# A change to a kernel

A Trainium2 kernel in Tile. Each change is traced through the code before it is run; then its result is given, and at the end why.

## The inputs

From the reference program:

~~~python
D_MODEL = 1024
BATCH = 1
SEQ = 256
DEPTH = 2
GRID_W = 64
CTX_LEN = 256
D_FF = 2816
N_MOD = 9
N_BRANCH = 3
FOURIER_GROUPS = 4
FOURIER_CH = 64
RET_HEADS = 6
RET_QK = 32
RET_V = 64
RET_CHUNK = 128
DIFF_HEADS = 6
DIFF_QK = 32
DIFF_V = 64
Q_BLOCK = 128
ROPE_BASE = 10000.0
EPS = 1e-6
F_W = FOURIER_GROUPS * FOURIER_CH
RET_QW = RET_HEADS * RET_QK
RET_VW = RET_HEADS * RET_V
DIFF_QW = DIFF_HEADS * 2 * DIFF_QK
DIFF_VW = DIFF_HEADS * DIFF_V
D_IN = F_W + 2 * RET_QW + 2 * RET_VW + 2 * DIFF_QW + DIFF_VW + N_BRANCH * D_MODEL
kernel_name = "hybrid_fourier_retention_diffattn_dit"
_drawn_inputs = setup_inputs
def setup_inputs(seed: int = 0) -> dict:
    key = jax.random.key(seed)
    ks = jax.random.split(key, 20)
    f32 = jnp.float32
    def nrm(k, shape, scale):
        return jax.random.normal(k, shape, f32) * scale
    base_logit = jnp.log(2.0 ** (5.0 + jnp.arange(RET_HEADS, dtype=f32)) - 1.0)
    return {
        "x": nrm(ks[0], (BATCH, SEQ, D_MODEL), 1.0),
        "c": nrm(ks[1], (BATCH, D_MODEL), 1.0),
        "ctx": nrm(ks[2], (BATCH, CTX_LEN, D_MODEL), 1.0),
        "c_ctx": nrm(ks[3], (D_MODEL,), 1.0),
        "w_ada": nrm(ks[4], (DEPTH, D_MODEL, N_MOD * D_MODEL), 0.5 * D_MODEL ** -0.5),
        "b_ada": nrm(ks[5], (DEPTH, N_MOD * D_MODEL), 0.02),
        "norm_g": 1.0 + nrm(ks[6], (DEPTH, 3, D_MODEL), 0.02),
        "ffn_w1": nrm(ks[7], (DEPTH, 2, D_MODEL, D_FF), D_MODEL ** -0.5),
        "ffn_w3": nrm(ks[8], (DEPTH, 2, D_MODEL, D_FF), D_MODEL ** -0.5),
        "ffn_w2": nrm(ks[9], (DEPTH, 2, D_FF, D_MODEL), D_FF ** -0.5),
        "w_in": nrm(ks[10], (DEPTH, D_MODEL, D_IN), D_MODEL ** -0.5),
        "ret_decay_logit": base_logit + nrm(ks[11], (DEPTH, 2, RET_HEADS), 0.01),
        "diff_lambda": nrm(ks[12], (DEPTH, 4, DIFF_QK), 0.1),
        "diff_subln": 1.0 + nrm(ks[13], (DEPTH, DIFF_V), 0.02),
        "w_branch_f": nrm(ks[14], (DEPTH, F_W, D_MODEL), F_W ** -0.5),
        "w_branch_r": nrm(ks[15], (DEPTH, RET_VW, D_MODEL), RET_VW ** -0.5),
        "w_branch_d": nrm(ks[16], (DEPTH, DIFF_VW, D_MODEL), DIFF_VW ** -0.5),
        "w_out": nrm(ks[17], (DEPTH, D_MODEL, D_MODEL), D_MODEL ** -0.5),
        "final_g": 1.0 + nrm(ks[18], (D_MODEL,), 0.02),
    }
def setup_inputs(seed=0):
    import zlib
    import numpy as np
    out = dict(_drawn_inputs(seed))
    spreads = {}
    factors = {'norm_g': 5.538, 'diff_subln': 26.972, 'final_g': 8.547}
    for name, (base, spread) in spreads.items():
        noise = np.random.default_rng([zlib.crc32(name.encode()), seed]).standard_normal(out[name].shape)
        drawn = base * np.exp(spread * noise) if base else spread * noise
        out[name] = jnp.asarray(drawn.astype(out[name].dtype))
    for name, factor in factors.items():
        out[name] = (out[name] * factor).astype(out[name].dtype)
    return out
~~~

## The kernel

This version passes the check below. Parts that the changes do not touch are left out, as marked.

~~~python
import math
from contextlib import ExitStack, contextmanager
from itertools import zip_longest
import numpy as np
import concourse.bass as bass
import concourse.tile as tile
from concourse import mybir
from concourse._compat import with_exitstack
F32 = mybir.dt.float32
F32R = mybir.dt.float32r
AF = mybir.ActivationFunctionType
ALU = mybir.AluOpType
AX = mybir.AxisListType
P = 128
D = 1024
KD = D // P
L = 256
NTOK = 2 * L
DEPTH = 2
DFF = 2816
KF = DFF // P
NMOD = 9
# ... lines 23 to 25 left out
DV = 64
EPS = 1e-6
SCALE = QK ** -0.5
O_F, O_RQ, O_RK, O_RV, O_RG, O_DQ, O_DK, O_DV, O_GT = 0, 256, 448, 640, 1024, 1408, 1792, 2176, 2560
# ... lines 30 to 67 left out
def dit_kernel(ctx: ExitStack, tc: tile.TileContext, I: dict, out: bass.AP):
    nc = tc.nc
    v, s, te, gp, sy = nc.vector, nc.scalar, nc.tensor, nc.gpsimd, nc.sync
    const = ctx.enter_context(tc.tile_pool(name="const", bufs=1))
# ... lines 72 to 89 left out
    def psum(name):
        return ps.tile([P, 2, 512], F32, tag="ps", name=name)
    def psum_bg(name):
        return ps.tile([P, 2, 512], F32, tag="psf", name=name)
# ... lines 94 to 108 left out
    ident = cload("k_ident", [P, P])
# ... lines 110 to 121 left out
    ones32 = const.tile([P, 32], F32, name="ones32")
# ... lines 123 to 129 left out
    cs = const.tile([P, KD, 2], F32, name="cs")
    ng = colT[:, 16:64].rearrange("p (l n k) -> p l n k", l=2, n=3)
    fg = colT[:, 64:72]
    modT, biasT = [], []
    for l in range(DEPTH):
        modT.append(const.tile([P, NMOD, KD, 2], F32, name=f"modT{l}"))
        biasT.append(const.tile([P, NMOD * KD], F32, name=f"biasT{l}"))
    amod = [const.tile([P, 3, KD, 2], F32, name=f"amod{l}") for l in range(DEPTH)]
    gmod = [const.tile([P, 3, KD, 2], F32, name=f"gmod{l}") for l in range(DEPTH)]
    def load_bias(l):
        br = sm.tile([P, L], F32, tag="sq", name=f"brow{l}")[0:72, 0:P]
        sy.dma_start(br, I["b_ada"][l].rearrange("(k p) -> k p", p=P))
        def turned():
            pb = psum_bg(f"pb{l}")
            te.transpose(pb[:, 0, 0:72], br, ident[0:72, 0:72])
            v.tensor_copy(biasT[l], pb[:, 0, 0:72])
        return turned
    def modulated(l, m):
        if m % 3 == 1:
            n = m // 3
            v.scalar_tensor_tensor(amod[l][:, n], modT[l][:, m], 1.0, ng[:, l, n].unsqueeze(2).to_broadcast([P, KD, 2]),
                                   op0=ALU.add, op1=ALU.mult)
        if m in (2, 5, 8):
            v.tensor_scalar_mul(gmod[l][:, (2, 8, 5).index(m)], modT[l][:, m], 0.5)
    def ada_first(q, c32):
        ws = []
        for k in range(0, KD, 2):
            ws.append(last_wada if q == 3 and k == KD - 2 else
                      xi.tile([P, 2, 2, L], F32, tag="wada", name="wada", bufs=15))
            for m in range(2):
                sy.dma_start(ws[-1][:, :, m], rowsof(I["w_ada"][0], k, 2, m * D + q * L, L))
        yield
        pa = psum_bg(f"pa{q}")
        for k in range(KD):
            for m in range(2):
                for b in range(2):
                    r = 32 * (2 * m + b)
                    te.matmul(pa[r:r + 32, 0, 0:P], c32[:, k, :], ws[k // 2][:, k % 2, m, b * P:(b + 1) * P],
                              start=(k == 0), stop=(k == KD - 1), tile_position=(0, r))
            if k % 2:
                yield
        mrow = qrow
        v.tensor_copy(mrow, pa[:, 0, 0:P])
        te.transpose(pa[:, 1, 0:P], mrow, ident)
        k2 = slice(2 * q, 2 * q + 2)
        v.tensor_tensor(modT[0][:, 0:2, k2], pa[:, 1, 0:P].rearrange("p (m b r) -> p m b r", m=2, b=2)[:, :, :, 0:2],
                        biasT[0][:, 0:16].rearrange("p (m k) -> p m k", m=2)[:, :, k2].unsqueeze(3)
                        .to_broadcast([P, 2, 2, 2]), ALU.add)
        v.scalar_tensor_tensor(amod[0][:, 0, k2], modT[0][:, 1, k2], 1.0,
                               ng[:, 0, 0, k2].unsqueeze(2).to_broadcast([P, 2, 2]), op0=ALU.add, op1=ALU.mult)
        yield
    def ada_load(l, m, k):
# ... lines 182 to 199 stand in the diff
                    for _ in pieces:
                        pass
                else:
                    made.append(pieces)
            yield
    def ada_end(l, m, acc, pool):
        yield
# ... lines 207 to 213 stand in the diff
        v.tensor_copy(mrow, pa[:, 0, :])
        yield
        for b in range(4):
            te.transpose(pa[:, 1, b * P:(b + 1) * P], mrow[:, b * P:(b + 1) * P], ident)
        yield
        v.tensor_tensor(modT[l][:, m].rearrange("p (h b) t -> p h b t", h=2),
# ... lines 220 to 250 stand in the diff
        while n > 0 and pending:
            try:
                next(pending[0])
                n -= 1
            except StopIteration:
                pending.pop(0)
    def weave(main, fill, share):
        due = 0.0
        live = True
        for _ in main:
            due += share
            while live and due >= 1:
                due -= 1
                live = next(fill, "end") != "end"
        for _ in fill:
# ... lines 266 to 274 left out
    def split(srcs, nk, n, own=None, eng=v):
# ... lines 276 to 281 left out
        split_act(hi, lo, raw, eng)
        return hi, lo
    def rowsof(w, k0, nk, c0, n):
        return w[k0 * P:(k0 + nk) * P, c0:c0 + n].rearrange("(k p) n -> p k n", p=P)
    def mm3(o, wt, k, c0, x, start, stop):
# ... lines 287 to 289 left out
        te.matmul(o, a, xh, start=start, stop=False)
        te.matmul(o, a, xl, start=False, stop=False)
        te.matmul(o, b, xh, start=False, stop=stop)
    def split_act(hi, lo, src, eng=v):
        s.copy(hi, src)
        eng.tensor_tensor(lo, src, hi.bitcast(F32), ALU.subtract)
# ... lines 296 to 300 left out
    class Stats:
        def __init__(self, name):
            self.name, self.n, self.more = name, [0, 0], []
            self.acc = sm.tile([P, NTOK], F32, tag="acc", name=f"acc_{name}", bufs=1)
        def add(self, k, t, apart=False):
            c = slice(t * L, (t + 1) * L)
            if self.n[t] == 0:
                s.activation(self.acc[:, c], X[0][:, k, c], AF.Square)
            else:
                sq = sm.tile([P, L], F32, tag="sq", name="sq")
                s.activation(sq, X[0][:, k, c], AF.Square)
                if apart:
                    self.more.append(sq)
                else:
                    v.tensor_tensor(self.acc[:, c], self.acc[:, c], sq, ALU.add)
            self.n[t] += 1
# ... lines 317 to 325 left out
    class Norm:
        def __init__(self, name, l, n, nt):
            self.name, self.l, self.n, self.nt = name, l, n, nt
            self.raw, self.shift = {}, 80 if name == "m0" else 0
# ... lines 330 to 356 left out
        def done(self):
            with tc.issue_after(self.last_act.ins), tc.issue_after(self.last_dve.ins):
                yield
    class Entry(Norm):
        def __init__(self, name, l, n, nt, weights, accs, early=False):
            super().__init__(name, l, n, nt)
            self.weights, self.gets, self.accs, self.early = weights, accs, [], early
# ... lines 364 to 387 left out
        def product(self, t, k):
# ... lines 389 to 394 left out
            for acc, chunks, (_, _, tiles) in zip(self.accs, self.chunks, self.gets):
                wt, k0, _ = chunks[k // 4]
# ... lines 397 to 432 left out
    def handover(product, residual, streams, st, entry):
        eng = mybir.EngineType
# ... lines 435 to 490 left out
        for _ in gen:
            pass
    def load(w, kt, c0, r0=0, places=None):
# ... lines 494 to 496 left out
    def to_residual(w, kt, x, nt, gate, st, pool, places, r0=0, entry=None, cgs=range(4)):
        for cg in cgs:
            if st is not None and cg == 3:
                chunks = load(w, kt, cg * 2 * P, r0, places(-(-kt // 4)))
                entry.prepare(pool)
                accs = {}
                def prod(t, d, a=0, b=KF):
                    c = slice(t * L, (t + 1) * L)
                    if a == 0:
                        accs[t, d] = (psum, psum_bg)[d]("py")[:, 0, 0:L]
# ... lines 507 to 510 left out
                def res(t, d):
                    residual(gate, 2 * cg + d, t, accs[t, d])
                    st.add(2 * cg + d, t, apart=(nt == L and d == 1))
                handover(prod, res, nt // L, st, entry)
            else:
                acc = psum("py")
                for k in range(0, kt, 4):
                    n = min(4, kt - k)
                    wt = split([rowsof(w, r0 + k, n, cg * 2 * P, 2 * P)], n, 2 * P)
                    for i in range(n):
                        for m in range(2):
                            mm3(acc[:, m, 0:nt], wt, i, m * P, (x[0][:, k + i, 0:nt], x[1][:, k + i, 0:nt]),
                                k + i == 0, k + i == kt - 1)
                    yield
                for t in range(nt // L):
                    for d in range(2):
                        residual(gate, 2 * cg + d, t, acc[:, d, t * L:(t + 1) * L])
                        if st is not None:
                            st.add(2 * cg + d, t)
    def ffn_entry(l, f, nt):
        return Entry(f"f{l}{f}", l, 2 * f, nt, lambda: [load(w[l, f], KD, 0) for w in (I["ffn_w1"], I["ffn_w3"])],
                     [(psum, "p1", 2), (psum_bg, "p3", 2)], early=(nt == L))
    class Unit:
# ... lines 534 to 540 stand in the diff
        want = 0.0
        def step():
            return next(steps, "end") != "end"
        def finish(everything=False):
            while made:
                if next(made[0], "end") == "end":
                    made.pop(0)
                if not everything:
                    return
        with tc.manual_schedule(engines={eng.PE, eng.DVE, eng.Activation}):
            for i in range(len(units) + 1):
# ... lines 552 to 559 stand in the diff
                while pi < min(len(units), i + 4):
                    while li < len(units) and (li <= pi or out + units[li].takes <= 3):
                        if units[li].load:
                            units[li].load()
                        out += units[li].takes
                        li += 1
                    units[pi].w = units[pi].prep()
                    out -= units[pi].gives
                    pi += 1
                if pi < len(units) and units[pi].first:
                    units[pi].first()
                for f in fills.get(i, ()):
                    f()
                finish()
                if prev:
                    for f in prev.end:
# ... lines 576 to 585 stand in the diff
            finish(True)
    class Forms:
        def __init__(self, norm, fp):
            hi, lo = norm.hi, norm.lo
            q = [[(x[:, 4 * c:4 * c + 4, 0:L], x[:, 4 * c:4 * c + 4, L:]) for x in (hi, lo)] for c in range(2)]
            (h11, h12), (l11, l12) = q[0]
            (h21, h22), (l21, l22) = q[1]
            z = [zone(i, F32R).rearrange("p (a k n) -> p a k n", a=3, k=4) for i in range(2)]
# ... lines 594 to 600 stand in the diff
                v.scalar_tensor_tensor(a, a, -1.0, b, op0=ALU.mult, op1=ALU.subtract)
            self.fills = {
                1: [lambda: whole(t[0], h11, l11), lambda: whole(t[1], h12, l12)],
                2: [lambda: whole(t[2], h22, l22), lambda: v.tensor_tensor(t[0], t[0], t[1], ALU.subtract),
                    lambda: v.tensor_tensor(t[1], t[2], t[1], ALU.subtract)],
                3: [lambda: split_act(z[0][:, 0], z[1][:, 0], t[0]), lambda: split_act(z[0][:, 2], z[1][:, 2], t[1])],
                4: [lambda: neg(t[0], t[2]), lambda: whole(t[1], h21, l21)],
                5: [lambda: split_act(z[0][:, 1], z[1][:, 1], t[0]), lambda: neg(t[0], t[1])],
                8: [lambda: split_act(h12, l12, t[0])]}
            self.b11, self.b21, self.b22, self.t4 = (h11, l11), (h21, l21), (h22, l22), (h12, l12)
            self.t1, self.t2, self.t3 = ((z[0][:, i], z[1][:, i]) for i in range(3))
            self.n = 0
        def places(self):
            return [x[:, 2 * NTOK:] for x in self.half] + [self.w1]
# ... lines 615 to 621 stand in the diff
                x[name] = load_raw([rowsof(w, 4 * i, 4, c0, 2 * P)], 4, 2 * P)
            return load
        def both(tag, first, second):
            t = x[tag] = fp.tile([P, 4, 2 * P], F32, tag=tag, name=tag, bufs=2)
            sy.dma_start(t, rowsof(first[0], 4 * first[1], 4, c0, 2 * P))
            gp.dma_start(t, rowsof(second[0], 4 * second[1], 4, c0, 2 * P), accum_op=ALU.add)
        def first_loads():
            both("s1", (wb, 0), (wb, 1))
            raw("a11", wa, 0)()
            both("s3", (wb, 0), (wa, 0))
        def whole(name):
            return lambda: split(x[name], 4, 2 * P)
        def summed(name, a, b):
            def add():
                x[name] = fm.sum_place()
                v.tensor_tensor(x[name], x[a], x[b], ALU.add)
            return add
        def part(bank, form, first=False):
            def mm(wt):
                if bank == "b" and first:
                    x["q1"], x["p5"], x["w1"] = fm.places()
                    pb, pac = psum("p1"), psum_bg("p3")
                    x["b"], x["c"], x["a"] = pb[:, 0], pac[:, 0], pac[:, 1]
                for k in range(4):
                    for m in range(2):
                        om, cm = x[bank][:, m * L:(m + 1) * L], slice(m * P, (m + 1) * P)
                        for n, (w, f) in enumerate(((0, 0), (0, 1), (1, 0))):
                            te.matmul(om, wt[w][:, k, cm], form[f][:, k], start=(first and k == m == n == 0),
                                      stop=(k == 3 and m == 1 and n == 2), skip_group_check=True)
            return mm
        def keep(place, bank):
            return lambda: s.copy(x[place], x[bank])
        def add(place, bank):
            return lambda: v.tensor_tensor(x[place], x[bank], x[place], ALU.add)
        def two(y):
            return y.rearrange("p (m n) -> p m n", m=2)
        def silu(h, place):
            def f():
                if h == 0:
                    x["gt"] = fp.tile([P, 2, NTOK], F32, tag="gt", name="gt")
                s.activation(x["gt"][:, :, h * L:(h + 1) * L], two(x[place]), AF.Silu)
            return f
        def gate(h, by):
            def f():
# ... lines 666 to 683 stand in the diff
        gate = gmod[l][:, f]
        with tc.tile_pool(name=f"ffn{l}{f}", bufs=1) as fp:
            g = {x: None for x in ("hi", "lo")}
            def places():
                for x in g:
                    g[x] = fp.tile([P, 8, NTOK], F32R, tag=f"g{x}", name=f"g{x}")
            def to(j):
                def done(gt):
                    if j == 0:
                        places()
                    split_act(g["hi"][:, 2 * j:2 * j + 2], g["lo"][:, 2 * j:2 * j + 2], gt)
                return done
            def chunk(w, r, n, c0, acc, start, stop, xs, **more):
                x = {}
                def load():
                    x["w"] = load_raw([rowsof(w, r, n, c0, 2 * P)], n, 2 * P)
                def mm(wt):
# ... lines 701 to 704 left out
                return Unit(mm, lambda: split(x["w"], n, 2 * P), load, 1, 1, **more)
            def ordinary(c):
                x = {}
                def acc(name):
                    def get():
                        if name not in x:
                            x[name] = {"p1": psum, "p3": psum_bg}[name](name)
                        return x[name]
                    return get
                def silu():
                    x["gt"] = fp.tile([P, 2, NTOK], F32, tag="gt", name="gt")
                    s.activation(x["gt"], x["p1"], AF.Silu)
                def gated():
                    v.tensor_tensor(x["gt"], x["gt"], x["p3"], ALU.mult)
# ... lines 719 to 725 stand in the diff
                            more.update(now=[gated], end=[lambda: to(c)(x["gt"])])
                        us.append(chunk(w, 4 * i, 4, c * 2 * P, acc(name), i == 0, i == 1,
                                        lambda i=i: (hhi, hlo, 4 * i), **more))
                return us
            late = []
            def down(cg, r0, kt, last, need):
# ... lines 732 to 738 stand in the diff
                        for d in range(2):
                            residual(gate, 2 * cg + d, t, x["py"][:, d, t * L:(t + 1) * L])
                def stats():
                    for t in range(2):
                        for d in range(2):
                            st.add(2 * cg + d, t)
                us = []
                for k in range(0, kt, 4):
                    n = min(4, kt - k)
                    more = {"cost": 0.22 * n}
                    if k + n == kt and need is None:
                        more.update(now=[added], end=[stats] if last else [])
                    us.append(chunk(w2, r0 + k, n, cg * 2 * P, acc, k == 0, k + n == kt,
# ... lines 752 to 758 stand in the diff
            gt = fp.tile([P, 2, NTOK], F32, tag="gt", name="gt")
            s.activation(gt, p1, AF.Silu)
# ... lines 761 to 777 stand in the diff
    def ffn(l, f, norm, mods, then):
        hhi, hlo = norm.hi, norm.lo
        w1, w3, w2 = I["ffn_w1"][l, f], I["ffn_w3"][l, f], I["ffn_w2"][l, f]
        st = Stats(f"f{l}{f}")
        with tc.tile_pool(name=f"ffn{l}{f}", bufs=1) as fp:
            def weights(n):
                return [tuple(fp.tile([P, 4, 2 * P], F32R, name=f"e{i}{x}") for x in ("hi", "lo")) for i in range(n)]
            pending[:] = [ada(mods, fp)]
            for g0, g1 in ((0, 6), (6, 11)):
                ghi, glo = (zone(i, F32R).rearrange("p (k n) -> p k n", k=12) for i in range(2))
                for g in range(g0, g1):
                    j = slice(2 * (g - g0), 2 * (g - g0) + 2)
                    gt = fp.tile([P, 2, L], F32, tag="gt", name="gt")
                    p1, p3 = norm.accs if g == 0 else (psum("p1"), psum_bg("p3"))
                    if g > 0:
                        for acc, w in ((p1, w1), (p3, w3)):
                            product(acc, load(w, KD, g * 2 * P), (hhi, hlo), L)
                            with norm.done():
                                background(1)
                        s.activation(gt, p1[:, :, 0:L], AF.Silu)
                        v.tensor_tensor(gt, gt, p3[:, :, 0:L], ALU.mult)
                    else:
                        norm.gated(gt)
                    split_act(ghi[:, j], glo[:, j], gt)
                run(to_residual(w2, 2 * (g1 - g0), (ghi, glo), L, gmod[l][:, f], st if g0 else None, fp, weights, 2 * g0, then))
# ... lines 803 to 808 left out
    def mixer_scalars(l):
        z = sm.tile([P, 12], F32, tag="z", name="z", bufs=1)
        sy.dma_start(z, I["ret_decay_logit"][l].rearrange("a h -> (a h)").unsqueeze(0).to_broadcast([P, 12]))
# ... lines 812 to 850 left out
    def in_weights(l, segs, c):
        runs = []
        for sg in segs:
            for c0, wd in sg:
                if runs and runs[-1][0] + runs[-1][1] == c0:
                    runs[-1][1] += wd
                else:
                    runs.append([c0, wd])
        return split([rowsof(I["w_in"][l], 4 * c, 4, c0, wd) for c0, wd in runs], 4, sum(wd for _, wd in runs))
    def mixer_entry(l):
        first = [[(O_RQ, P)], [(O_RK, P)]], [[(O_RQ + P, 64), (O_RK + P, 64)], [(O_DK, P)]]
        return Entry(f"m{l}", l, 1, NTOK, lambda: [[(in_weights(l, sg, c), 4 * c, 4) for c in range(2)] for sg in first],
                     [(psum, "pj", 2), (psum, "pj", 2)])
    def mixer(l, nq, entry, mods, then):
# ... lines 865 to 875 left out
        def drain():
            while later:
                later.pop(0)()
        def proj(segs, n, evac):
            acc = psum_bg("pj")
            for c in range(2):
# ... lines 882 to 884 left out
                    for j in range(len(segs)):
                        mm3(acc[:, j, 0:n], wt, k, j * P, hx(kk, n), kk == 0, kk == KD - 1)
                drain()
                if c == 0:
                    yield
            for j in range(len(segs)):
                evac(j, acc[:, j, 0:n])
            yield
        with tc.tile_pool(name=f"mx{l}", bufs=1) as mp:
            z0, z1 = zone(0), zone(1)
            def within(z, o, n, w):
# ... lines 896 to 902 stand in the diff
            mixed = [None, mp.tile([P, 4, nq], F32, name=f"mixB{l}") if shared else X[0][:, 0:4, L:NTOK]]
            ml = ExitStack()
            mq = ml.enter_context(tc.tile_pool(name=f"mq{l}", bufs=1))
            mt = ml.enter_context(tc.tile_pool(name=f"mt{l}", bufs=2))
            def roped(dst, a, n, which, parts):
                rt = mt.tile([P, 2, L], F32, tag="rt", name="rt")
                raw, t1 = rt[:, 0], rt[:, 1]
                s.copy(raw, a[:, 0:L])
                if n > L:
                    for t, (p0, p1) in zip(dst, parts):
                        s.copy(t[0:p1 - p0, L:n], a[p0:p1, L:n])
                def rotate():
                    pp = psum_bg("pp")
                    te.matmul(pp[:, 0, 0:L], perm[:, which], raw, start=True, stop=True)
                    v.tensor_tensor(t1, raw, rope[:, 2 * which], ALU.mult)
                    v.tensor_tensor(raw, pp[:, 0, 0:L], rope[:, 2 * which + 1], ALU.mult)
                    for t, (p0, p1) in zip(dst, parts):
                        v.tensor_tensor(t[0:p1 - p0, 0:L], t1[p0:p1], raw[p0:p1], ALU.add)
                later.append(rotate)
# ... lines 922 to 950 left out
            def stack(q, k, qs, ks, heads, tags):
                ENG = (v.tensor_copy, s.copy)
                n = 0
                for src, dst, lows in ((k, ks, (0, 0, 1)), (q, qs, (0, 1, 0))):
                    w, rows = dst.shape[-1], slice(0, 32 * heads)
                    part = [(mt if tags[i] == "rt" else mq).tile([P, NTOK], F32R, tag=tags[i], name=f"part{i}")[rows, 0:w]
# ... lines 957 to 1045 left out
            def retention():
                for j in range(HEADS // 2):
# ... lines 1048 to 1063 left out
                    for t in range(nq // L):
# ... lines 1065 to 1082 left out
                        for n, jt in enumerate(keys):
                            for i in range(2):
                                te.matmul(pO[DV * i:DV * (i + 1), 0, 0:L], rv[:, jt, (2 * j + i) * DV:(2 * j + i + 1) * DV],
                                          sds[i][:, n], start=(n == 0), stop=(n == len(keys) - 1),
                                          tile_position=(0, DV * i))
# ... lines 1088 to 1096 left out
            def attention():
                depth = 1 if shared else 2
                late = []
                for j in range(HEADS // 2):
# ... lines 1101 to 1105 left out
                    for t in range(nq // L):
                        k0, nk = (0, 4) if t == 0 else (2, 2)
                        aT = []
                        for it in range(2):
                            for i in range(2):
# ... lines 1111 to 1113 left out
                                sums = mt.tile([P, 2], F32, tag="sums", name="sums")
# ... lines 1115 to 1128 left out
                                def values(j=j, t=t, it=it, i=i, k0=k0, nk=nk, ex=ex, aT=aT):
# ... lines 1130 to 1138 left out
                                    def pv():
                                        for kt in range(nk):
                                            for i in range(2):
                                                h = 2 * j + i
                                                te.matmul(pT[DV * i:DV * (i + 1), 1, 0:L],
                                                          dv[:, k0 + kt, h * DV:(h + 1) * DV], aT[i][:, kt],
                                                          start=(kt == 0), stop=(kt == nk - 1),
                                                          tile_position=(0, DV * i))
# ... lines 1147 to 1163 left out
            wb = [(I["w_branch_f"][l], 2), (I["w_branch_r"][l], 3), (I["w_branch_d"][l], 3)]
            def merged(n, get, pool):
# ... lines 1166 to 1168 left out
                late = None
                for d in range(0, KD, 2):
                    acc = get("pg")
                    for c in range(2):
                        wt = split([rowsof(win, 4 * c, 4, O_GT + n * D + d * P, 256)], 4, 256)
                        for k in range(4):
# ... lines 1175 to 1177 left out
                            if k == 1:
                                yield
                        if c == 0 and late is not None:
                            late()
                        yield
                    gts = [pool.tile([P, NTOK], F32, tag=f"g{m}", name="gt")[:, 0:nq] for m in range(2)]
                    for m in range(2):
                        s.activation(gts[m], acc[:, m, 0:nq], AF.Tanh, scale=0.5)
                    wt = split([rowsof(w, 0, nk, d * P, 256)], nk, 256, eng=gp)
                    def branch(d=d, gts=gts, wt=wt):
# ... lines 1188 to 1191 left out
                        for m in range(2):
                            o, gt = mixed[d // 4][:, d % 4 + m], gts[m]
                            to = o if n == 0 else gt
                            v.scalar_tensor_tensor(to, gt, 1.0, acc[:, m, 0:nq], op0=ALU.add, op1=ALU.mult)
                            if n > 0:
                                v.tensor_tensor(o, o, gt, ALU.add)
                    late = branch
                late()
                yield
            def fills():
                yield from merged(0, psum_bg, mq)
                yield from merged(1, psum_bg, mq)
            weave(attention(), fills(), 0.6 if nq > L else 1.1)
            readout(2, attention_out)
            ml.close()
            if shared:
                X[0] = xp.tile([P, KD, NTOK], F32, tag="x", name="xT")
                sy.dma_start(X[0], kept)
            with tc.tile_pool(name=f"mm{l}", bufs=1) as mm:
                if not shared:
                    mm.tile([P, 48], F32, name="pad")
                for n, _ in enumerate(merged(2, psum_bg, mm)):
                    tick(n % 4 > 0)
                mhi = mm.tile([P, KD, nq], F32R, name="mhi")
                mlo = mm.tile([P, KD, nq], F32R, name="mlo")
                for d in range(0, KD, 2):
                    split_act(mhi[:, d:d + 2, 0:nq], mlo[:, d:d + 2, 0:nq], mixed[d // 4][:, d % 4:d % 4 + 2])
                for n, _ in enumerate(to_residual(I["w_out"][l], KD, (mhi, mlo), nq, gmod[l][:, 2], st, mm, weight_places,
                                                  entry=then)):
                    tick()
        return st
    def start():
        entry = ffn_entry(0, 0, NTOK)
# ... lines 1225 to 1228 left out
        eng = mybir.EngineType
        with tc.manual_schedule(engines={eng.PE, eng.DVE, eng.Activation}):
# ... lines 1231 to 1233 left out
            steps = [ada_first(q, c32) for q in range(4)]
            for q in range(4):
                if q == 3:
                    raw += [load_raw([rowsof(w, 4, 4, 0, 2 * P)], 4, 2 * P) for w in w13]
                next(steps[q])
            for t in range(4):
                pt = psum("px")
                for k in range(KD):
                    te.transpose(pt[:, k // 4, (k % 4) * P:(k % 4 + 1) * P], xr[t][:, k * P:(k + 1) * P], ident)
                s.activation(junk, xr[t], AF.Square, accum_out=ms[:, 0, t:t + 1])
                v.tensor_copy(X[0][:, :, t * P:(t + 1) * P], pt.rearrange("p a (b t) -> p (a b) t", t=P))
                if t == 1:
                    pt = psum_bg("pt_rows")
                    te.transpose(pt[:, 0, 0:72], rows[0:72, :], ident[0:72, 0:72])
                    v.tensor_copy(colT, pt[:, 0, 0:72])
                    s.activation(cs, colT[:, 0:16].rearrange("p (t k) -> p k t", t=2), AF.Silu)
# ... lines 1250 to 1262 left out
            entry.accs = [psum("p1"), psum_bg("p3")]
# ... lines 1264 to 1266 left out
            chunks = [split(raw[i], 4, 2 * P, eng=gp) for i in range(2)]
            run(steps[0])
            for q in range(4):
                more = steps[q + 1] if q < 3 else iter(())
                for _ in zip(range(2 if q == 0 else 4), more):
# ... lines 1272 to 1274 left out
                if q == 2:
                    chunks = [split(raw[i], 4, 2 * P, eng=gp) for i in (2, 3)]
# ... lines 1277 to 1279 left out
                for i, k in enumerate((2 * q, 2 * q + 1)):
                    for acc, wt in zip(entry.accs, chunks):
                        for m in range(2):
                            mm3(acc[:, m, :], wt, k % 4, m * P, (entry.hi[:, k], entry.lo[:, k]), k == 0, k == KD - 1)
                        next(more, None)
# ... lines 1285 to 1288 left out
    bias = load_bias(0)
    after = start()
    entry = mixer_entry(0)
    ffn_both(0, 0, after, [(0, m) for m in range(2, 6)], entry, True)
    load_mixer_consts()
    with after.done():
        for l in range(DEPTH):
            mixer_scalars(l)
    after = ffn_entry(0, 1, NTOK)
    mixer(0, NTOK, entry, [(0, m) for m in (6, 7)], after)
    load_bias(1)()
# ... lines 1300 to 1308 stand in the diff
def kernel(**inputs):
    import concourse.bacc as _bacc
    from concourse.bass_utils import run_bass_kernel_spmd as _run
    nc = _bacc.Bacc("TRN2", target_bir_lowering=False, num_devices=1, dynamic_dma_scratch_size=2048)
    arrays, args = {}, {}
    for name in _INS:
        arrays[name] = np.ascontiguousarray(inputs[name])
    arrays.update(_constants())
    for name, a in arrays.items():
        args[name] = nc.dram_tensor(name, a.shape, mybir.dt.from_np(a.dtype), kind="ExternalInput").ap()
    o = nc.dram_tensor("out", (1, L, D), F32, kind="ExternalOutput").ap()
# ... lines 1320 to 1323 left out
~~~

## The check

Each version is built for the chip and then run in the instruction-level simulator with its race detector on. The run must end, and the outputs must be finite and agree with the reference within bounds. A version can fail by a data race, a semaphore race, a deadlock, NaN or inf, wrong values, a read of memory that it has not written, or a refusal by the build. The simulator fills memory that was never written with NaN and refuses most reads of bytes that still belong to an earlier tile. Tile gives a tile its slot at its first write; tiles of one tag take their slots in the order in which the code first writes them, while other ready work may be reordered; a deadlock over slots is found when the kernel is built. The race detector takes semaphore waits and drains, with what follows from them, as order. Queue order serves between TensorE's matmuls and transposes, except in the row-tile case below; on another engine it does not order a compute instruction's write after an earlier compute instruction's read, whatever the distance. It also counts as data races, when nothing orders them, two engines on one PSUM bank and 32-partition quadrant, reads included; two matmuls from different row tiles of one tiling mode into one bank and quadrant; and two Pool instructions in which different Q7 cores both read or both write the same 16 partitions, the cores being counted from each operand's start partition. A wait on an engine's compute instruction covers its earlier compute instructions. Most reads of SBUF or PSUM bytes last written under another tensor's name are refused, padding included.

## Change 1, to the kernel above

~~~diff
--- before.py
+++ after.py
@@ -182,18 +182,18 @@
         w = wr.tile([P, D], F32, tag="wr", name="wada")
         sy.dma_start(w, I["w_ada"][l, k * P:(k + 1) * P, m * D:(m + 1) * D])
         return w
-    def ada(mods, pool, made=None):
+    def ada(mods, pool, made=None, engs=None):
         steps = [(l, m, k) for l, m in mods for k in range(KD)]
         ahead = ada_load(*steps[0]) if steps else None
         for n, (l, m, k) in enumerate(steps):
             w, ahead = ahead, ada_load(*steps[n + 1]) if n + 1 < len(steps) else None
             if k == 0:
-                acc = pool.tile([P, 2, D], F32, tag="aacc", name="aacc")
-            for t in range(2):
+                acc = [pool.tile([P, D], F32, tag=f"aacc{t}", name=f"aacc{t}") for t in range(2)]
+            for t, eng in enumerate(engs or (v, gp)):
                 if k == 0:
-                    v.tensor_scalar_mul(acc[:, t], w, cs[:, k, t:t + 1])
+                    eng.tensor_scalar_mul(acc[t], w, cs[:, k, t:t + 1])
                 else:
-                    v.scalar_tensor_tensor(acc[:, t], w, cs[:, k, t:t + 1], acc[:, t], op0=ALU.mult, op1=ALU.add)
+                    eng.scalar_tensor_tensor(acc[t], w, cs[:, k, t:t + 1], acc[t], op0=ALU.mult, op1=ALU.add)
             if k == KD - 1:
                 pieces = ada_end(l, m, acc, pool)
                 if made is None:
@@ -207,7 +207,7 @@
         yield
         pa = psum_bg(f"pa{l}_{m}")
         for q in range(4):
-            te.matmul(pa[32 * q:32 * q + 32, 0, :], ones32, acc[:, q % 2, (q // 2) * 512:(q // 2 + 1) * 512],
+            te.matmul(pa[32 * q:32 * q + 32, 0, :], ones32, acc[q % 2][:, (q // 2) * 512:(q // 2 + 1) * 512],
                       start=True, stop=True, tile_position=(0, 32 * q))
         yield
         mrow = pool.tile([P, 512], F32, tag="mrow", name="mrow")
@@ -220,31 +220,6 @@
                         pa[:, 1, :].rearrange("p (b h t r) -> p h b t r", b=4, h=2, t=2)[:, :, :, :, 0],
                         biasT[l][:, 8 * m:8 * m + 8].rearrange("p (h b) -> p h b", h=2).unsqueeze(3)
                         .to_broadcast([P, 2, 4, 2]), ALU.add)
-        modulated(l, m)
-    def ada_apart(l, m, pool, made):
-        pa = psum_bg(f"pa{l}_{m}")
-        v.memset(pa[:, 0, 0:L], 0.0)
-        ahead = ada_load(l, m, 0)
-        yield
-        for k in range(KD):
-            w, ahead = ahead, ada_load(l, m, k + 1) if k + 1 < KD else None
-            for q in range(4):
-                te.matmul(pa[32 * q:32 * q + 2, 0, 0:L], cs[:, k], w[:, q * L:(q + 1) * L],
-                          start=(k == 0), stop=(k == KD - 1), tile_position=(0, 32 * q))
-            if k == KD - 1:
-                made.append(ada_apart_end(l, m, pa, pool))
-            yield
-    def ada_apart_end(l, m, pa, pool):
-        mrow = pool.tile([P, 512], F32, tag="mrow", name="mrow")[:, 0:L]
-        v.tensor_copy(mrow, pa[:, 0, 0:L])
-        yield
-        for b in range(2):
-            te.transpose(pa[:, 1, b * P:(b + 1) * P], mrow[:, b * P:(b + 1) * P], ident)
-        yield
-        v.tensor_tensor(modT[l][:, m].rearrange("p (q b) t -> p q b t", q=4),
-                        pa[:, 1, 0:L].rearrange("p (b q r) -> p q b r", b=2, q=4)[:, :, :, 0:2],
-                        biasT[l][:, 8 * m:8 * m + 8].rearrange("p (q b) -> p q b", q=4).unsqueeze(3)
-                        .to_broadcast([P, 4, 2, 2]), ALU.add)
         modulated(l, m)
     pending = []
     def background(n):
@@ -534,7 +509,7 @@
         def __init__(self, mm, prep, load=None, takes=0, gives=0, now=(), end=(), cost=1.0, need=None, first=None):
             self.mm, self.prep, self.load, self.takes, self.gives, self.first = mm, prep, load, takes, gives, first
             self.now, self.end, self.cost, self.need = now, end, cost, need
-    def pipeline(units, fills, steps, total, made, apart):
+    def pipeline(units, fills, steps, total, made):
         eng = mybir.EngineType
         scale = total / sum(u.cost for u in units[:-3])
         li = pi = out = did = 0
@@ -552,8 +527,7 @@
                 prev = units[i - 1] if i else None
                 if prev:
                     if prev.need is not None:
-                        while did < prev.need and step():
-                            did += 1
+                        assert did >= prev.need, did
                         finish(True)
                     for f in prev.now:
                         f()
@@ -576,10 +550,10 @@
                         f()
                 if i < len(units):
                     want += units[i].cost * scale
-                    while did < min(total, int(want + 1e-6)) and step():
-                        did += 1
-                    for _ in range(2):
-                        next(apart, None)
+                    if units[i].cost:
+                        for _ in range(2):
+                            if did < min(total, int(want + 1e-6)) and not (made and did % KD == 0) and step():
+                                did += 1
                     units[i].mm(units[i].w)
             while step():
                 pass
@@ -594,7 +568,7 @@
             self.half = [half_zone(i) for i in range(2)]
             self.w1 = sp.tile([P, NTOK], F32, tag="w1", name="w1")
             t = [x[:, 0:D].rearrange("p (k n) -> p k n", k=4) for x in self.half]
-            t.append(fp.tile([P, 2, D], F32, tag="aacc", name="ft")[:, 0].rearrange("p (k n) -> p k n", k=4))
+            t.append(fp.tile([P, D], F32, tag="aacc0", name="ft").rearrange("p (k n) -> p k n", k=4))
             def whole(o, a, b):
                 v.tensor_tensor(o, a.bitcast(F32), b.bitcast(F32), ALU.add)
             def neg(a, b):
@@ -615,7 +589,7 @@
         def sum_place(self):
             self.n += 1
             return self.half[self.n % 2][:, 0:D].rearrange("p (k n) -> p k n", k=4)
-    def seven(fm, wa, wb, c0, fp, done):
+    def seven(fm, wa, wb, c0, fp, done, cost):
         x = {}
         def raw(name, w, i):
             def load():
@@ -666,18 +640,17 @@
                 g = x["gt"][:, :, h * L:(h + 1) * L]
                 v.scalar_tensor_tensor(g, two(x[by]), -1.0, g, op0=ALU.mult, op1=ALU.mult)
             return f
-        cost = 0
         return [
-            Unit(part("b", fm.b11, True), whole("a11"), first_loads, 1, 0, [keep("q1", "b")], cost=cost),
-            Unit(part("c", fm.t1, True), whole("s1"), None, 0, 0, [keep("p5", "c")], cost=cost),
-            Unit(part("b", fm.t2), whole("s2"), None, 0, 1, [keep("w1", "b")], cost=1, first=summed("s2", "s1", "a11")),
+            Unit(part("b", fm.b11, True), whole("a11"), first_loads, 1, 0, [keep("q1", "b")], cost=0),
+            Unit(part("c", fm.t1, True), whole("s1"), None, 0, 0, [keep("p5", "c")], cost=0),
+            Unit(part("b", fm.t2), whole("s2"), None, 0, 1, [keep("w1", "b")], cost=cost, first=summed("s2", "s1", "a11")),
             Unit(part("a", fm.b21, True), whole("a12"), raw("a12", wa, 1), 1, 0, [add("q1", "a")], [silu(0, "q1")], cost=cost),
-            Unit(part("b", fm.t3), whole("s3"), None, 0, 0, [add("p5", "b")], cost=cost),
-            Unit(part("c", fm.b22), whole("s4"), None, 0, 1, [add("w1", "c")], [silu(1, "w1")], cost=cost,
+            Unit(part("b", fm.t3), whole("s3"), None, 0, 0, [add("p5", "b")], cost=0),
+            Unit(part("c", fm.b22), whole("s4"), None, 0, 1, [add("w1", "c")], [silu(1, "w1")], cost=0,
                  first=summed("s4", "s2", "a12")),
             Unit(part("b", fm.t4), whole("a22"), raw("a22", wb, 1), 1, 1, [gate(0, "b"), gate(1, "p5")],
-                 [lambda: done(x["gt"])], cost=cost)]
-    def ffn_both(l, f, norm, mods, then, first, extra=None):
+                 [lambda: done(x["gt"])], cost=0)]
+    def ffn_both(l, f, norm, mods, then, first):
         hhi, hlo = norm.hi, norm.lo
         w1, w3, w2 = I["ffn_w1"][l, f], I["ffn_w3"][l, f], I["ffn_w2"][l, f]
         st = Stats(f"f{l}{f}")
@@ -719,7 +692,7 @@
                 us = []
                 for n, (w, name) in enumerate(((w1, "p1"), (w3, "p3"))):
                     for i in range(2):
-                        more = {"cost": 1 if c > 1 else 0}
+                        more = {"cost": early}
                         if i and name == "p1":
                             more["end"] = [silu]
                         elif i:
@@ -732,7 +705,7 @@
                 x = {}
                 def acc():
                     if not x:
-                        x["py"] = psum("py")
+                        x["py"] = psum_bg("py") if cg % 2 else psum("py")
                     return x["py"]
                 def added():
                     for t in range(2):
@@ -752,7 +725,7 @@
                                     lambda k=k: (g["hi"], g["lo"], k), **more))
                 if need is not None:
                     late.append((added, need))
-                elif late:
+                elif late and cg == 2:
                     us[0].now, us[0].need = [late[0][0]], late.pop()[1]
                 return us
             p1, p3 = norm.accs
@@ -761,17 +734,17 @@
             v.tensor_tensor(gt, gt, p3, ALU.mult)
             to(0)(gt)
             fm = Forms(norm, fp)
-            units = ordinary(1) + ordinary(2)
-            for c0, c1 in ((3, 4), (4, 8), (8, 11)):
-                g0 = 0 if c0 == 3 else c0
+            early = 1.0 if first else 0.5
+            units = ordinary(1)
+            for c0, c1 in ((2, 4), (4, 8), (8, 11)):
+                g0 = 0 if c0 == 2 else c0
                 for c in range(c0, c1):
-                    units += seven(fm, w1, w3, c * 2 * P, fp, to(c - g0))
+                    units += seven(fm, w1, w3, c * 2 * P, fp, to(c - g0), 2 * early if c < 4 else 0.8)
                 for cg in range(4 if c1 < KF // 2 else 3):
                     units += down(cg, 2 * g0, 2 * (c1 - g0), c1 == KF // 2, KD if first and cg == g0 == 0 else None)
             made = []
             with norm.done():
-                pipeline(units, fm.fills, ada(mods, fp, made), KD * len(mods), made,
-                         ada_apart(*extra, fp, made) if extra else iter(()))
+                pipeline(units, fm.fills, ada(mods, fp, made), KD * len(mods), made)
             for _ in to_residual(w2, 6, (g["hi"], g["lo"]), NTOK, gate, st, fp, weight_places, 16, then, (3,)):
                 pass
         return st
@@ -896,7 +869,7 @@
                 return z[:, o:o + n * w].rearrange("p (n w) -> p n w", n=n)
             br = [within(z0, 0, 2, nq), within(z0, 2 * nq, 3, nq), within(z1, 0, 3, nq)]
             dv = within(z1, 3 * nq, 4, HEADS * DV)
-            pending[:] = [ada(mods, mp)]
+            pending[:] = [ada(mods, mp, engs=(gp, gp))]
             def tick(n=1):
                 with entry.done():
                     background(n)
@@ -1300,9 +1273,9 @@
     entry = ffn_entry(1, 0, NTOK)
     ffn_both(0, 1, after, [(0, 8)] + [(1, m) for m in range(3)], entry, True)
     after = mixer_entry(1)
-    ffn_both(1, 0, entry, [(1, m) for m in range(3, 7)], after, False, (1, 7))
+    ffn_both(1, 0, entry, [(1, m) for m in range(3, 7)], after, False)
     entry = ffn_entry(1, 1, L)
-    mixer(1, L, after, [], entry)
+    mixer(1, L, after, [(1, 7)], entry)
     ffn(1, 1, entry, [(1, 8)], Output())
 _INS = ["x", "c", "ctx", "c_ctx", "w_ada", "b_ada", "norm_g", "ffn_w1", "ffn_w3", "ffn_w2", "w_in",
         "ret_decay_logit", "diff_lambda", "diff_subln", "w_branch_f", "w_branch_r", "w_branch_d", "w_out", "final_g"]
~~~

### Trace

1. Hunks in order.
- `ada`: one `aacc` tile [P,2,D] becomes two tiles `aacc0`/`aacc1` [P,D]. Column 0 is accumulated on `v` and column 1 on `gp` (or on `engs`).
- `ada_end`: the matmul operand is `acc[q % 2][:, ...]`.
- `ada_apart` and `ada_apart_end` are removed.
- `pipeline`: the `apart` argument is removed. `need` becomes an assert. At most two ada steps run per costed unit, and none at a multiple of KD while `made` is full.
- `Forms`: `ft` moves to tag `aacc0`, shape [P,D].
- `seven`: a `cost` argument, given to units 2 and 3 of each group.
- `ordinary`: cost is `early` instead of 1 or 0.
- `down`: odd `cg` takes `psum_bg`. The late add is hung on `cg == 2`.
- Unit list: `ordinary(2)` is gone and `seven` starts at c=2.
- `mixer`: `ada(mods, mp, engs=(gp, gp))`.
- Driver: (1,7) moves from `extra` to the mixer of layer 1.

2. New operands of `ada`. `w` is [P,D] F32 in SBUF, `cs[:, k, t:t + 1]` is a [P,1] in SBUF, and `acc[t]` is SBUF. GpSimd touches no PSUM here, which is the rule that the Trainium skill's page on PSUM sets. Core k serves its own 16 partitions, so `acc[t]` read and rewritten by consecutive Pool instructions stays on the same core, all operands starting at partition 0. Whether the builder takes `scalar_tensor_tensor` on Pool is not shown by any printed line, and the Trainium skill does not say. That remains a small open risk.

3. `ada_end` slices. q=0: `acc[0][:, 0:512]`; q=1: `acc[1][:, 0:512]`; q=2: `acc[0][:, 512:1024]`; q=3: `acc[1][:, 512:1024]`. Each equals the old `acc[:, q % 2, ...]`. The values and the transposed read `(b h t r)` still match.

4. Bytes of the tags. Before, `aacc` held 2·1024·4 = 8192 bytes per partition. Now `aacc0` and `aacc1` hold 4096 each, 8192 together. `ft` shares the `aacc0` slot and adds nothing.

5. The slot of `aacc0`. The pool is `tc.tile_pool(name=f"ffn{l}{f}", bufs=1)`, so one slot. It has two kinds of user: `ft`, and `acc[0]` of each ada module. A slot goes to a tile at its first write, not at `fp.tile(...)` in `Forms.__init__`. The question is which is written first, `ft` or `acc[0]`. The writes of `ft` (`t[2]`) are in the fills: `2: [lambda: whole(t[2], h22, l22), ...]`. Its last read is in `4: [lambda: neg(t[0], t[2]), ...]`. So `ft` lives from loop trip i=2 to i=4.

6. When the first ada step comes, in `ffn_both(0, 0, after, [(0, m) for m in range(2, 6)], entry, True)`. `total` = 8·4 = 32 and `early` = 1.0. Costs:
- `ordinary(1)`: 4 units of 1.0 = 4.
- c=2,3: two units of 2·early each = 4 per c, 8 in all.
- c=4..7: 1.6 each = 6.4. c=8..10: 1.6 each = 4.8.
- `down` with kt=8: 0.88·2 = 1.76 per cg, 7.04 per group of four, two such groups = 14.08.
- `down` with kt=6: 0.88+0.44 = 1.32, three of them = 3.96.
The sum is 41.24. `units[:-3]` drops 0.44+0.88+0.44 = 1.76 and leaves 39.48. `scale` = 32/39.48 = 0.8105.

7. First trips of `pipeline`.
- i=0: no fill key 0; `want` = 0.81, `int` = 0, no step.
- i=1: the fills write `t[0]` and `t[1]`, not `t[2]`. `want` = 1.62, `int` = 1, `did` = 0, `made` empty, so `step()` runs once. The generator executes k=0 before its first yield: `eng.tensor_scalar_mul(acc[t], w, cs[:, k, t:t + 1])`, with `v` for t=0. This is the first write under tag `aacc0`, and `acc[0]` takes the only slot. `did` = 1.
- i=2: the fills run before the step code and issue `whole(t[2], h22, l22)` on `v`. That is the first write of `ft`, and it needs the `aacc0` slot.

8. Can `acc[0]` be released before that write? Its later accessors are the `v.scalar_tensor_tensor` of k=1..7 and the matmuls q=0 and q=2 of `ada_end`, which come only after k=7. At i=2 only k=0 has been issued. k=1 comes in i=2 after the fills (`want` = 2.43), k=2 at i=3 (3.24), k=3 at i=6 (4.86), k=4 and 5 at i=7 (6.48), k=6 and 7 at i=13 (8.1). All of them are later than the `ft` write.

9. Could the scheduler put these DVE operations ahead of the `ft` write? The loop is inside `tc.manual_schedule(engines={eng.PE, eng.DVE, eng.Activation})`, so the order on DVE and PE is that of the code. The k=1 update is a DVE instruction behind the `ft` write on the same engine. The `ft` write waits for the release of `acc[0]`, and the release waits for an instruction behind the `ft` write. That closes a cycle. Giving `ft` the slot first instead would need its write ahead of the k=0 write, against the order in which the code writes tiles of one tag.

10. Contrast with the version before, to check the reading. There `ordinary(1)` cost 0, so `want` stayed 0 through i=3. The first ada step could come at i=4, after that trip's fills had issued `neg(t[0], t[2])`, the last read of `ft`. The old order was `ft` whole, then `aacc`. The new cost `early` on units 0 to 3 is what interleaves the two lifetimes.

11. The assert. `need` = KD = 8 hangs on unit 0 of cg=2 of the first group, index 4+14+4 = 22, tested at i=23. By step 8 `did` reaches 8 at i=13, provided the two-step cap allows it: i=7 does two and i=13 does two. So `assert did >= prev.need` holds and tracing goes on.

12. `down` banks. cg=0 holds `psum` until the `now` of cg=2's first unit, while cg=2's first matmul already writes another `psum` tile. This needs two `ps` slots, and the pool's line is left out. cg=1 and cg=3 use `psum_bg`, whose count is also left out. No verdict rests on this.

13. Mixer with `engs=(gp, gp)`. `acc[0]` and `acc[1]` live in `mp`, where no `ft` exists, so no slot conflict arises. (1,7) is made in mixer 1, and `modulated(1, 7)` feeds the entry of f=1, which comes later. The removal of `extra` leaves no caller of `ada_apart`.

14. Weighing. The cycle of steps 7 to 9 is in the first `ffn_both` call and does not depend on timing: one `aacc0` slot, `acc[0]` written at i=1, `ft` demanded at i=2, and the rest of `acc[0]`'s updates behind it in fixed DVE order. Pool legality of `scalar_tensor_tensor` is the only open point that could come earlier, and nothing printed speaks against it. The forecast is a slot deadlock found when the kernel is built.

Verdict before the run: it deadlocks (chance of passing: 5 in 100).

### Result

The version was refused by the build.

~~~text
ValueError: I-734: Engine Pool is invalid for TensorScalarPtr instruction. Must be DVE. A scalar_tensor_tensor runs only on the Vector engine (DVE), and the compiler refuses the program. Use nc.vector.scalar_tensor_tensor
  line 747, in ffn_both: pipeline(units, fm.fills, ada(mods, fp, made), KD * len(mods), made)
  line 555, in pipeline: if did < min(total, int(want + 1e-6)) and not (made and did % KD == 0) and step():
  line 518, in step: return next(steps, "end") != "end"
  line 196, in ada: eng.scalar_tensor_tensor(acc[t], w, cs[:, k, t:t + 1], acc[t], op0=ALU.mult, op1=ALU.add)
~~~

## Trying a fix

The message refuses Pool for scalar_tensor_tensor, which must be on DVE. The change's `enumerate(engs or (v, gp))` sends `eng.scalar_tensor_tensor` to `gp` at k=1; `gp.tensor_scalar_mul` at k=0 was accepted. Pool needs a multiply and an add. Their product can use the half-width `mrow` tag, which every such pool already has.
Two faults wait behind it. Trace steps 7 to 9 give the `aacc0` cycle. Also, with `ordinary(2)` gone, `seven` starts at unit 4: with pi = i + 4, `s2` overwrites `t[1]` at i=2 and `s4` overwrites `t[0]` at i=5, while the fills use them until i=5 and i=8. The fills must therefore finish with `t[1]` and `ft` at i=1, and split `t[0]` at i=4, after `ordinary(1)` has read `h12`.

~~~diff
--- before.py
+++ after.py
@@ -193,6 +193,12 @@
                 if k == 0:
                     eng.tensor_scalar_mul(acc[t], w, cs[:, k, t:t + 1])
+                elif eng is v:
+                    v.scalar_tensor_tensor(acc[t], w, cs[:, k, t:t + 1], acc[t], op0=ALU.mult, op1=ALU.add)
                 else:
-                    eng.scalar_tensor_tensor(acc[t], w, cs[:, k, t:t + 1], acc[t], op0=ALU.mult, op1=ALU.add)
+                    for h in range(2):
+                        hs = slice(h * 512, (h + 1) * 512)
+                        prod = pool.tile([P, 512], F32, tag="mrow", name="prod")
+                        eng.tensor_scalar_mul(prod, w[:, hs], cs[:, k, t:t + 1])
+                        eng.tensor_tensor(acc[t][:, hs], acc[t][:, hs], prod, ALU.add)
             if k == KD - 1:
                 pieces = ada_end(l, m, acc, pool)
@@ -575,11 +581,11 @@
                 v.scalar_tensor_tensor(a, a, -1.0, b, op0=ALU.mult, op1=ALU.subtract)
             self.fills = {
-                1: [lambda: whole(t[0], h11, l11), lambda: whole(t[1], h12, l12)],
-                2: [lambda: whole(t[2], h22, l22), lambda: v.tensor_tensor(t[0], t[0], t[1], ALU.subtract),
-                    lambda: v.tensor_tensor(t[1], t[2], t[1], ALU.subtract)],
-                3: [lambda: split_act(z[0][:, 0], z[1][:, 0], t[0]), lambda: split_act(z[0][:, 2], z[1][:, 2], t[1])],
-                4: [lambda: neg(t[0], t[2]), lambda: whole(t[1], h21, l21)],
-                5: [lambda: split_act(z[0][:, 1], z[1][:, 1], t[0]), lambda: neg(t[0], t[1])],
-                8: [lambda: split_act(h12, l12, t[0])]}
+                1: [lambda: whole(t[0], h11, l11), lambda: whole(t[1], h12, l12),
+                    lambda: whole(t[2], h22, l22), lambda: v.tensor_tensor(t[0], t[0], t[1], ALU.subtract),
+                    lambda: v.tensor_tensor(t[1], t[2], t[1], ALU.subtract),
+                    lambda: split_act(z[0][:, 0], z[1][:, 0], t[0]), lambda: split_act(z[0][:, 2], z[1][:, 2], t[1]),
+                    lambda: neg(t[0], t[2]), lambda: whole(t[1], h21, l21),
+                    lambda: split_act(z[0][:, 1], z[1][:, 1], t[0]), lambda: neg(t[0], t[1])],
+                4: [lambda: split_act(h12, l12, t[0])]}
             self.b11, self.b21, self.b22, self.t4 = (h11, l11), (h21, l21), (h22, l22), (h12, l12)
             self.t1, self.t2, self.t3 = ((z[0][:, i], z[1][:, i]) for i in range(3))
~~~

Pool now gets only a form accepted at k=0 and the `tensor_tensor` that `split` already uses there. `ft` is read for the last time before the first ada step, and both half zones are free before `s2` and `s4`. The product adds no tag. Risks remain: the space that mixer 1 needs for (1, 7), the PSUM slots behind odd `cg`, and zones likely free by i=1. A pass is somewhat likelier than not. Chance of passing: 62 in 100.

The patched version was refused by the build.

~~~text
ValueError: Not enough space for pool "mt1" with 16.125 kb per partition, max_allocated=0 in MemoryType.SB. There was 12.1875 kb per partition left
  Pool allocated at kernel.py:885
  line 1300, in kernel: dit_kernel(tc, args, o)
~~~

### A second try, on top of the first

The run shows that the Pool refusal is gone and that a fault it hid now shows. Pool `mt1` needs 16.125 kb per partition and finds 12.1875, so 3.9375 kb are missing. The change gives mixer 1 `[(1, 7)]` where it had `[]`. The pool `mp` then holds `aacc0` and `aacc1`, 4 kb each, and `mrow`, 2 kb: 10 kb in all, where 22.1875 kb were left before. Dropping `mrow` alone would not be enough. Mixer 1 thus has no room for an accumulator. `ffn_both(1, 0)` already has these tiles, and `amod` of (1, 7) is needed only by the entry after mixer 1, so its list can take the module through `ada` at no cost in space. Mixer 0 keeps `engs=(gp, gp)`, and `ada_apart` stays removed.

~~~diff
--- before.py
+++ after.py
@@ -1280,7 +1280,7 @@
     ffn_both(0, 1, after, [(0, 8)] + [(1, m) for m in range(3)], entry, True)
     after = mixer_entry(1)
-    ffn_both(1, 0, entry, [(1, m) for m in range(3, 7)], after, False)
+    ffn_both(1, 0, entry, [(1, m) for m in range(3, 8)], after, False)
     entry = ffn_entry(1, 1, L)
-    mixer(1, L, after, [(1, 7)], entry)
+    mixer(1, L, after, [], entry)
     ffn(1, 1, entry, [(1, 8)], Output())
 _INS = ["x", "c", "ctx", "c_ctx", "w_ada", "b_ada", "norm_g", "ffn_w1", "ffn_w3", "ffn_w2", "w_in",
~~~

Mixer 1 returns to the space that it had in the passing version. In `ffn_both(1, 0)` the total becomes 40 against a cost of 33.48, a scale of about 1.195: `want` is 0.60 at i=0, so the first step still follows the fills of i=1, and the two-step cap leaves room for 40. Open are the PSUM slots behind odd `cg` and the early zone writes, which the stop over space may have hidden. Chance of passing: 64 in 100.

The patched version passed the check.

The run confirms that the patched version builds and meets the bounds (it was not run on a chip). It cures the fault. It gives up (1, 7) in mixer 1 and the spread of the fills over the trips. The forms on Pool pass; the reordered fills were never tested alone, so no run shows that the `aacc0` cycle or the overwritten half zones would have failed. "Mixer 1 thus has no room for an accumulator" is false: 22.1875 - 16.125 leaves 6.0625 kb, enough for one of 4 kb, not both.

## Why change 1 failed

The deciding rule is the message's own: this operation exists for the Vector engine only, so its sum needs a multiply and an add on Pool. The second refusal's rule is that pools open together must fit in one partition. Before the change every printed `scalar_tensor_tensor` was on `v`, and mixer 1 had an empty module list, so its pool held neither accumulators nor `mrow`.

On a chip. The build refuses this version, so no program exists and nothing reaches a chip.

The trace in hindsight. Step 2 went wrong. It saw the operation on Pool and left it as "a small open risk"; step 14 then set it aside because "nothing printed speaks against it". The printed code gave a hint that was not used: every printed `scalar_tensor_tensor` of the passing kernel is on `v`, while work given to `gp` is `tensor_tensor` through `split(..., eng=gp)` or a DMA. Step 14 was right that such a refusal could come earlier than the deadlock, but its forecast still named the deadlock.

Step 4 compared the tags only where `aacc` had been before. Step 13 looked in mixer 1 for a slot conflict and not for space, which the second run refused. Step 10 saw what the new costs do to `ft`, but the trace did not ask what the shift of `seven` by four units does to the half zones that the fills share with `summed`.

The counts of steps 6 to 8 hold on recount: 41.24, 39.48, 0.8105, and `did` = 8 at i=13. The slot cycle of steps 7 to 9 was not run by itself. In the patched version it cannot arise, because the last read of `ft` is issued in the fills of i=1, ahead of the first ada step.

To carry over. When a change moves an operation from `nc.vector` to `nc.gpsimd`, check that this exact operation is allowed on Pool, apart from its operands' memories; `scalar_tensor_tensor` is not. Rank a refusal at the instruction call ahead of any deadlock found at scheduling. When work moves to another phase, add its tiles to the space of that phase's pools.
